# A change to a kernel

A Trainium2 kernel in Tile. Each change is traced through the code before it is run; then its result is given, and at the end why.

## The inputs

From the reference program:

~~~python
D_MODEL = 1024
BATCH = 1
SEQ = 1024
DEPTH = 1
GRID_W = 64
CTX_LEN = 256
D_MIX = D_MODEL
N_GROUPS = 4
D_GROUP = D_MIX // N_GROUPS
CONV_WIDTH = 31
FNET_HEADS = 4
FNET_HEAD_DIM = D_GROUP // FNET_HEADS
NA_HEADS = 4
NA_HEAD_DIM = D_GROUP // NA_HEADS
NA_WIN_ROWS = 8
NA_WIN_COLS = 16
NA_QBLOCK_COLS = 16
NA_KBLOCK_COLS = NA_QBLOCK_COLS + NA_WIN_COLS
SSM_GROUP_CH = 16
SSM_GROUPS = D_GROUP // SSM_GROUP_CH
SSM_STATE = 64
D_FF = 4 * D_MODEL
EPS = 1e-6
COLS_CONV = 2 * D_GROUP
COLS_FNET = D_GROUP
COLS_NA = 3 * D_GROUP
COLS_SSM = D_GROUP
IN_COLS = COLS_CONV + COLS_FNET + COLS_NA + COLS_SSM
kernel_name = "hybrid_parallel_group_dit_block"
_first_inputs = setup_inputs
_narrow_inputs = setup_inputs
~~~

The reference program's inputs, by name, type and shape:

~~~text
x: float32 [1, 1024, 1024]
c: float32 [1, 1024]
ctx: float32 [1, 256, 1024]
c_ctx: float32 [1024]
w_mod: float32 [1, 1024, 6144]
b_mod: float32 [1, 6144]
g_norm_mix: float32 [1, 1024]
w_in: float32 [1, 1024, 1792]
conv_w_dw: float32 [1, 31, 256]
conv_b_dw: float32 [1, 256]
conv_ln_g: float32 [1, 256]
conv_ln_b: float32 [1, 256]
conv_w_pw: float32 [1, 256, 256]
conv_b_pw: float32 [1, 256]
fnet_w: float32 [1, 256, 256]
fnet_b: float32 [1, 256]
na_rpb: float32 [1, 4, 15, 31]
ssm_a_re: float32 [1, 2, 16, 64]
ssm_a_im: float32 [1, 2, 16, 64]
ssm_log_dt: float32 [1, 2, 16]
ssm_b_re: float32 [1, 2, 16, 64, 16]
ssm_b_im: float32 [1, 2, 16, 64, 16]
ssm_c_re: float32 [1, 2, 16, 16, 64]
ssm_c_im: float32 [1, 2, 16, 16, 64]
ssm_d: float32 [1, 256]
ssm_w_glu: float32 [1, 256, 512]
ssm_b_glu: float32 [1, 512]
g_group: float32 [1, 1024]
w_out: float32 [1, 1024, 1024]
b_out: float32 [1, 1024]
g_norm_mlp: float32 [1, 1024]
w_ff1: float32 [1, 1024, 4096]
b_ff1: float32 [1, 4096]
w_ff2: float32 [1, 4096, 1024]
b_ff2: float32 [1, 1024]
g_final: float32 [1024]
~~~

## The kernel

This version passes the check below. Parts that the changes do not touch are left out, as marked.

~~~python
from contextlib import ExitStack
import numpy as np
import concourse.bass as bass
import concourse.tile as tile
from concourse import mybir
F32 = mybir.dt.float32
F32R = mybir.dt.float32r
I32 = mybir.dt.int32
AF = mybir.ActivationFunctionType
ALU = mybir.AluOpType
AX = mybir.AxisListType
PSUM = bass.MemoryType.PSUM
DRAM = bass.MemoryType.DRAM
P = 128
T = 1024
H = 512
TC = 256
EPS = 1e-6
# ... lines 19 to 25 stand in the diff
                  ("b_ff2", 8), ("g_group", 8), ("w_dw", 62), ("b_dw", 2),
                  ("ln_g", 2), ("ln_b", 2), ("b_pw", 2), ("b_fnet", 2), ("b_glu", 4),
                  ("ssm_d", 8), ("are", 16), ("aim", 16), ("cc", 16), ("g_final", 8), ("b_ff1", 32)):
    COLS[_name] = (_n, _w)
    _n += _w
NCOLS = _n
CST = {}
_n = 0
for _name, _w in (("ident", 128), ("bdc", 128), ("bds", 128), ("nidx", NQ), ("sel", 2), ("idk", 16),
                  ("rowm", 24), ("colm", 96)):
    CST[_name] = (_n, _w)
    _n += _w
NCST = _n
def ap(t, off, pat):
    return bass.AP(tensor=t.tensor, offset=t.offset + off, ap=[list(p) for p in pat])
def body(tc, A, out, dbg=None):
    nc = tc.nc
    V, S, G, PE, SP = nc.vector, nc.scalar, nc.gpsimd, nc.tensor, nc.sync
    dbg = dbg or {}
    X1 = 0
    SQ1 = V
    NG, NS, NM, NF, NA = False, False, True, False, True
    es = ExitStack()
    def open_pool(name, side=None, space=None, stack=None):
        kw = dict(name=name, bufs=1)
        if space is not None:
            kw["space"] = space
        if side is not None:
            kw["side"] = side
        if space is not DRAM:
            kw["reuse_waits"] = "tile"
        return (stack or es).enter_context(tc.tile_pool(**kw))
    def tap(name, src):
        if name in dbg:
            SP.dma_start(dbg[name], src)
    const = open_pool("const", "left")
    low = ExitStack()
    clow = open_pool("clow", "left", stack=low)
    wts = open_pool("wts", "left", stack=low)
    gv = open_pool("gv", "left", stack=low)
    hps = ExitStack()
    hp = open_pool("hp", "right", stack=hps)
    dram = open_pool("dram", space=DRAM)
    cur = {}
    def psum_phase(**tags):
        if cur:
            cur["stack"].close()
        cur["stack"] = ExitStack()
        cur["pool"] = open_pool("psum", space=PSUM, stack=cur["stack"])
        cur["tags"] = tags
    def ps_tile(tag, name, n=512):
        return cur["pool"].tile([P, n], F32, name=name, tag=tag, bufs=cur["tags"][tag])
    def mm_tile(name="mm"):
        return ps_tile("mm", name)
    def at_tile(name="at"):
        return ps_tile("at", name)
    def st_tile(name="st"):
        return ps_tile("st", name)
    psum_phase(mm=2, at=2, st=2, gv=1, gn=1)
    cols = clow.tile([P, NCOLS - 40], F32, name="cols")
    SP.dma_start(cols, A["cols"][:, 0:NCOLS - 40])
    colf = const.tile([P, 40], F32, name="colf")
    ident = const.tile([P, P], F32, name="ident")
    cst = clow.tile([P, NCST - P], F32, name="cst")
    def C(name, i=0, n=1):
        o, w = COLS[name]
        return cols[:, o + i:o + i + n]
    def CF(name, i=0, n=1):
        o, w = COLS[name]
        return colf[:, o - NCOLS + 40 + i:o - NCOLS + 40 + i + n]
    def K(name):
        o, w = CST[name]
        return cst[:, o - P:o - P + w]
    inv256 = clow.tile([P, P], F32, name="inv256")
    V.memset(inv256, 1.0 / 256)
    invc = const.tile([P, 2], F32, name="invc")
    V.memset(invc[:, 0:1], 1.0 / 1024)
    V.memset(invc[:, 1:2], 1.0 / 256)
    epsc = const.tile([P, 1], F32, name="epsc")
    V.memset(epsc, EPS)
# ... lines 106 to 113 left out
    S.activation(cth, cc, AF.Tanh, scale=0.5)
    V.scalar_tensor_tensor(sT[:, :, 0:2], cth.rearrange("p (k v) -> p k v", v=2), 1.0,
                           cc.rearrange("p (k v) -> p k v", v=2), ALU.add, ALU.mult)
    def gemv(pool, wm, n, place, pt=None):
        pg = (pt or st_tile)("pg")
        for k in range(8):
            q = k % 4
            PE.matmul(pg[32 * q:32 * q + 32, :n], sT[:, k, :], wm(k), start=k < 4, stop=k >= 4,
                      skip_group_check=True)
        rows = pool.tile([P, n], F32, name="gv_rows", tag="gv_rows", bufs=2)
        S.copy(rows, pg[:, :n])
# ... lines 125 to 129 left out
    def set_mod(t, k, src):
        V.tensor_scalar(mod[:, t, k, :src.shape[-1]], src, 0.5, C("b_mod", t * 8 + k), ALU.mult, ALU.add)
    def rsqrt(pool, src, n, scale=1.0):
        rt = lambda name, dt=F32: pool.tile([P, 4], dt, name=name, tag=name, bufs=2)[:, :n]
        x, f, t, g = rt("rx"), rt("rf"), rt("rt"), rt("rg", I32)
        V.tensor_scalar(x, src, scale, EPS, ALU.mult, ALU.add)
# ... lines 136 to 179 left out
        S.activation(hi, t, AF.Identity, bias=sh)
# ... lines 181 to 187 left out
    def load_w(src, lo_eng=None, name="w"):
        raw = wts.tile([P, 8, P], F32, name="wraw", tag="wraw", bufs=3)
        SP.dma_start(raw, src)
# ... lines 191 to 193 left out
        (lo_eng or G).tensor_tensor(lo, raw, hi.bitcast(F32), ALU.subtract)
        return hi, lo
    def mm3(o, pairs):
        n = len(pairs)
        for i, (sh, sl, mh, ml) in enumerate(pairs):
# ... lines 199 to 201 left out
    def split(dst_hi, dst_lo, src, lo_eng=None):
        S.activation(dst_hi, src, AF.Copy)
        (lo_eng or G).tensor_tensor(dst_lo, src, dst_hi.bitcast(F32), ALU.subtract)
    def group_norm_d(pool, g, src, dst):
        sq = [pool.tile([P, H], F32, name="gsq", tag="gsq", bufs=2) for _ in range(2)]
        for m in range(2):
            S.activation(sq[m], src[m], AF.Square)
        V.tensor_tensor(sq[0], sq[0], sq[1], ALU.add)
        rs = rstd_bc(pool, sq[0], H, 1, lambda name: ps_tile("gn", name), NG)
        for m in range(2):
            V.scalar_tensor_tensor(src[m], src[m], C("g_group", 2 * g + m), rs, ALU.mult, ALU.mult)
            SP.dma_start(dst[m], src[m])
# ... lines 214 to 232 left out
    def norm_x(hf, pb, k):
        a_, b_ = normchunk(p1, xt[hf][k], H, gsc[:, k, 0:1], mod[:, 0, k, 0:1], pb, "x", "h", hp)
        hh[hf].append(a_)
        hl[hf].append(b_)
# ... lines 237 to 245 left out
    def add_rstd(hf):
        pbs.append(sumsq(p1, xt[hf], H, (V, SQ1)[hf]))
        S.copy(pbs[hf], rstd_bc(p1, pbs[hf], H, 0, (mm_tile, at_tile)[hf], NS))
    load_x(0)
    SP.dma_start(ident, A["cst"][:, 0:P])
    for k in range(8):
# ... lines 252 to 255 left out
        gemv(p1, wm, 256, lambda b, src, k=k: set_mod(b, k, src))
        V.tensor_scalar(gsc[:, k, :], mod[:, 1, k, :], 1.0, C("g_mix", k), ALU.add, ALU.mult)
        if k < 3:
            cw[FIRST[k]] = load_w(A["w_in"][FIRST[k]], G)
# ... lines 260 to 272 left out
    def mods(n):
        for _ in range(n):
            i, rows = mod_state
            if i < MODS:
# ... lines 277 to 279 left out
                for k in range(8):
                    q = k % 4
                    PE.matmul(pg[32 * q:32 * q + 32, :], sT[:, k, :], wm[:, k, :], start=k < 4, stop=k >= 4,
                              skip_group_check=True)
            if rows is not None:
                t, k = divmod(i - 1, 8)
                c0 = 2 * P + 2 * (i - 1)
                PE.matmul(gvp[:, c0:c0 + 2], rows, K("sel"), start=True, stop=True, skip_group_check=True)
# ... lines 288 to 292 left out
            if i < MODS:
                mod_state[0], mod_state[1] = i + 1, gv.tile([P, P], F32, name="gv_rows", tag="gv_rows", bufs=2)
                S.copy(mod_state[1], pg)
    def x_steps(w, hf, done, tag="mm"):
        o = ps_tile(tag, "mm")
        for k in range(8):
            for i, (a_, b_) in enumerate(((w[0], hh), (w[0], hl), (w[1], hh))):
                PE.matmul(o, a_[:, k, :], b_[hf][k], start=k == 0 and i == 0, stop=k == 7 and i == 2)
# ... lines 301 to 309 left out
    def ev_ssm(m, hf, o):
        t = e2_tile("pS").rearrange("p (j c) -> p j c", j=8)
        S.copy(t[:, ::-1, :], o.rearrange("p (c j) -> p j c", j=8))
        S.dma_start(us_d[m * P:(m + 1) * P, :, 32 + hf * 64:96 + hf * 64], t)
    def ev_k(ti, hf, o):
        t = e2_tile("kt")
        S.copy(t, o)
        S.dma_start(k_d[(ti - 8) * P:(ti - 7) * P, TC + hf * H:TC + (hf + 1) * H], t)
    def ev_q(ti, hf, o):
        t = qt_[ti][:, hf * H:(hf + 1) * H]
        S.copy(t.rearrange("p (j r c) -> p j r c", j=4, c=16), o.rearrange("p (r j c) -> p j r c", j=4, c=16))
        S.dma_start(q_d[(ti - 6) * P:(ti - 5) * P, hf * H:(hf + 1) * H], t)
    def ev_u(ti, hf, o):
        t = e2_tile("ut")
        S.copy(t, o)
# ... lines 325 to 345 left out
    for m in range(2):
        o = c_tile(cw[12 + m])
        pC = xp.tile([P, 8, 32], F32, name="pC", tag="pC", bufs=1)
        S.copy(pC[:, ::-1, :], o[:, :TC].rearrange("p (c j) -> p j c", j=8))
        S.dma_start(us_d[m * P:(m + 1) * P, :, 0:32], pC)
    def k_ctx(ti):
        o = c_tile(cw[ti])
        kc = xp.tile([P, TC], F32, name="kc", tag="pC", bufs=1)
        S.copy(kc, o[:, :TC])
# ... lines 355 to 359 left out
    sp = open_pool("ssm", "right", stack=sset)
# ... lines 361 to 364 left out
    E_ = G
# ... lines 366 to 406 left out
    S.activation(sn, tau, AF.Sin, scale=TWO_PI)
    S.activation(s2, tau, AF.Sin, scale=PI_)
# ... lines 409 to 418 left out
    tt(mr, mr, cm, ALU.add)
    mi = pw_i[:, 1, :]
    zr, zi, iv, t0 = tn("zr"), tn("zi"), tn("iv"), tn("t0")
    tt(iv, are, are, ALU.mult)
    tt(t0, aim, aim, ALU.mult)
    tt(iv, iv, t0, ALU.add)
    V.reciprocal(iv, iv)
    tt(zr, mr, are, ALU.mult)
    tt(t0, mi, aim, ALU.mult)
    tt(zr, zr, t0, ALU.add)
    tt(zr, zr, iv, ALU.mult)
    tt(zi, mi, are, ALU.mult)
    tt(t0, mr, aim, ALU.mult)
    tt(zi, zi, t0, ALU.subtract)
    tt(zi, zi, iv, ALU.mult)
    def cmul(orr, oi, ar_, ai_, br_, bi_, shape, tg, eng, neg_i=False):
        def tmp_():
            if shape is None:
                return sp.tile([P, 2, 160], F32, name="cm", tag="ss", bufs=4).rearrange(
                    "p a b -> p (a b)")[:, :256].rearrange("p (a b) -> p a b", a=16)
            return tp.tile(shape, F32, name="cm", tag=tg, bufs=2)
        t1, t2 = tmp_(), tmp_()
        eng.tensor_tensor(t1, ai_, bi_, ALU.mult)
        eng.tensor_tensor(orr, ar_, br_, ALU.mult)
        eng.tensor_tensor(orr, orr, t1, ALU.subtract)
        eng.tensor_tensor(t2, ai_, br_, ALU.mult)
        eng.tensor_tensor(oi, ar_, bi_, ALU.mult)
        if neg_i:
            V.scalar_tensor_tensor(oi, oi, -1.0, t2, ALU.mult, ALU.subtract)
        else:
            eng.tensor_tensor(oi, oi, t2, ALU.add)
    def powstep(lo, n, base):
        bc = lambda t: t[:, base, None, :].to_broadcast([P, n, 16])
        cmul(pw_r[:, lo:lo + n, :], pw_i[:, lo:lo + n, :], bc(pw_r), bc(pw_i),
             pw_r[:, lo - base:lo - base + n, :], pw_i[:, lo - base:lo - base + n, :], [P, n, 16], f"pt{n}", E_)
    powstep(2, 1, 1)
    powstep(3, 2, 2)
    powstep(5, 4, 4)
    powstep(9, 1, 8)
    pa_r = sp.tile([P, 10, 16], F32, name="pa_r")
    pa_i = sp.tile([P, 10, 16], F32, name="pa_i")
    pb_r = sp.tile([P, 8, 16], F32, name="pb_r")
    pb_i = sp.tile([P, 8, 16], F32, name="pb_i")
    for dst, src in ((pa_r, pw_r), (pa_i, pw_i)):
        V.tensor_copy(dst[0:64], src[0:64])
        V.tensor_copy(dst[64:128], src[64:128, ::-1, :])
    for dst, src in ((pb_r, pw_r), (pb_i, pw_i)):
        V.tensor_copy(dst[0:64], src[0:64, 0:8, :])
        V.tensor_copy(dst[64:128], src[64:128, 7::-1, :])
    rho, th_h, th_l = [tn(n, sp) for n in ("rho", "thh", "thl")]
    th8 = tn("th8")
    tt(rho, Ee, Ee, ALU.mult)
    tt(rho, rho, rho, ALU.mult)
    tt(rho, rho, rho, ALU.mult)
    E_.tensor_scalar(th8, tau, 8.0, 1.0, ALU.mult, ALU.mult)
    frac(th8)
    E_.tensor_scalar(th_h, th8, 1536.0, 1536.0, ALU.add, ALU.subtract)
    tt(th_l, th8, th_h, ALU.subtract)
    bn = [sp.tile([P, 2, 160], F32, name="bn", tag="ss", bufs=4).rearrange("p a b -> p (a b)")[:, :256]
          for _ in range(2)]
    cn = sp.tile([P, 2, 256], F32, name="cn")
    for i in range(2):
        SP.dma_start(bn[i], A["bnat"][:, i, :])
    SP.dma_start(cn, A["cnat"])
    b3 = lambda t: t.rearrange("p (g m) -> p g m", g=16)
    bc16 = lambda t: t[:, :, None].to_broadcast([P, 16, 16])
    bb_r = sp.tile([P, 16, 16], F32, name="bb_r")
    bb_i = sp.tile([P, 16, 16], F32, name="bb_i")
    cmul(bb_r, bb_i, bc16(zr), bc16(zi), b3(bn[0]), b3(bn[1]), None, "ss", G)
    tst.close()
    bm = sp.tile([P, 2, 16, 32], F32, name="bm")
    G.memset(bm[:, :, :, 16:32], 0.0)
    G.tensor_copy(bm[:, 0, :, 0:16], bb_r)
    G.tensor_copy(bm[:, 1, :, 0:16], bb_i)
    GB = 2
    NB_ = 16 // GB
    fl = lambda t: t.rearrange("p g q -> p (g q)")
    v4 = lambda t: t.rearrange("p g (s m) -> p g s m", m=16)
    sp2 = open_pool("ssm2", "right", stack=sset)
    def tmp(name, w, tag):
# ... lines 499 to 506 stand in the diff
        pbx = lambda t: t[:, :, gs].rearrange("p j g -> p g j")[:, :, :, None].to_broadcast([P, GB, 8, 16])
        bbx = lambda t: t[:, gs, None, :].to_broadcast([P, GB, 8, 16])
        wn = [tms(f"wn{i}", P) for i in range(2)]
        t1, t2 = tms("ws1", P), tms("ws2", P)
        G.tensor_tensor(v4(wn[0]), pbx(pb_r), bbx(bb_r), ALU.mult)
        G.tensor_tensor(v4(t1), pbx(pb_i), bbx(bb_i), ALU.mult)
        V.tensor_tensor(wn[0], wn[0], t1, ALU.subtract)
# ... lines 514 to 520 stand in the diff
        G.tensor_tensor(v4(ca[:, 0]), pax(pa_r), cx(0), ALU.mult)
        G.tensor_tensor(v4(t1), pax(pa_i), cx(1), ALU.mult)
        G.tensor_tensor(ca[:, 0], ca[:, 0], t1, ALU.subtract)
        G.tensor_tensor(v4(ca[:, 1]), pax(pa_r), cx(1), ALU.mult)
        G.tensor_tensor(v4(t2), pax(pa_i), cx(0), ALU.mult)
# ... lines 526 to 536 stand in the diff
        V.scalar_tensor_tensor(kt_[:, 112:128], K("idk")[:32 * GB], C("ssm_d", b)[:32 * GB],
                               kt_[:, 112:128], ALU.mult, ALU.add)
        tz = sp.tile([P, GB, P], F32, name="tz", tag="tz", bufs=3)
        for g in range(GB):
            o_ = (g0 + g) * 240
            SP.dma_start(ap(kb, o_, [[3840, 16], [1, 240]]), kt_[32 * g:32 * g + 16, :])
            SP.dma_start(tz[:, g, :], ap(kb, o_, [[16, 8], [3840, 16], [1, 128]]))
        wt = sp.tile([P, GB, 2, P], F32, name="wt", tag="wt", bufs=3)
        pt = st_tile("pt")
        for g in range(GB):
# ... lines 547 to 553 stand in the diff
        for g in range(GB):
            S.activation(ph[:, g, :], K("nidx"), AF.Copy, scale=th_h[:, g0 + g:g0 + g + 1])
        V.tensor_scalar(fl(p2), fl(ph), MAGIC, MAGIC, ALU.add, ALU.subtract)
        V.tensor_tensor(fl(ph), fl(p2), fl(ph), ALU.subtract)
        for g in range(GB):
            V.scalar_tensor_tensor(ph[:, g, :], K("nidx"), th_l[:, g0 + g:g0 + g + 1], ph[:, g, :],
                                   ALU.mult, ALU.subtract)
        V.tensor_scalar(fl(p2), fl(ph), MAGIC, MAGIC, ALU.add, ALU.subtract)
        V.tensor_tensor(fl(ph), fl(p2), fl(ph), ALU.subtract)
        snt = sp2.tile([P, GB, NQ], F32, name="snt", tag="sn", bufs=2)
        cst_ = sp2.tile([P, GB, NQ], F32, name="cst_", tag="cs_", bufs=2)
        S.activation(fl(snt), fl(ph), AF.Sin, scale=-TWO_PI)
        S.activation(fl(p2), fl(ph), AF.Sin, scale=PI_)
# ... lines 567 to 573 stand in the diff
            SP.dma_start(U[:, g, 0:160], ap(us_d, (GB * b + g) * 16 * 1280, [[160, 8], [1280, 16], [1, 160]]))
        G.tensor_copy(U[:, :, 160:192], U[:, :, 0:32])
        Ss = sp2.tile([P, 2, GB, NQ], F32, name="Ss", tag="Ss", bufs=2)
        for g in range(GB):
            ps = at_tile("ps")
# ... lines 579 to 585 stand in the diff
        V.tensor_tensor(fl(r1), s_r, fl(cst_), ALU.mult)
        G.tensor_tensor(fl(r2), s_i, fl(snt), ALU.mult)
        V.tensor_tensor(fl(r3), s_i, fl(cst_), ALU.mult)
        G.tensor_tensor(fl(r4), s_r, fl(snt), ALU.mult)
        V.tensor_tensor(fl(r1), fl(r1), fl(r2), ALU.add)
# ... lines 591 to 600 stand in the diff
        G.tensor_tensor(h2_, Ss[:, 1, :, xs], snt[:, :, xs], ALU.mult)
        V.tensor_tensor(h3, Ss[:, 1, :, xs], cst_[:, :, xs], ALU.mult)
        G.tensor_tensor(h4, Ss[:, 0, :, xs], snt[:, :, xs], ALU.mult)
        V.tensor_tensor(h1, h1, h2_, ALU.subtract)
        V.tensor_tensor(h3, h3, h4, ALU.add)
        py = at_tile("py")
# ... lines 607 to 614 stand in the diff
            S.dma_start(ap(ys_d, (GB * b + g) * 16 * 1024, [[128, 8], [1024, 16], [1, 128]]), yt[:, g, :])
    ready = [ssm_setup(0) + ssm_tables(0)]
    for b in range(NB_):
        if b + 1 < NB_:
            ready.append(ssm_setup(b + 1) + ssm_tables(b + 1))
        ssm_main(b, *ready[b])
    tap("ys", ys_d)
    sset.close()
    mods(1)
    cw[9] = load_w(A["w_in"][9])
    for hf in range(2):
        ev_k(9, hf, x_tile(cw[9], hf))
    k_ctx(9)
    mods(0)
    for ti in (4, 5):
        w = load_w(A["w_in"][ti])
        for hf in range(2):
            ev_u(ti, hf, x_tile(w, hf))
            mods(2)
    wv = []
    for q in range(2):
        wv.append(load_w(A["w_v"][q]))
    wv = [[t.rearrange("p a b -> p (a b)").rearrange("p (k c) -> p k c", c=256) for t in w] for w in wv]
    for tb in range(10):
        o = mm_tile()
        pairs = []
        for k in range(8):
            if tb < 8:
                hf, b = divmod(tb, 4)
                a_, b_ = hh[hf][k][:, b * P:(b + 1) * P], hl[hf][k][:, b * P:(b + 1) * P]
            else:
                b = tb - 8
                a_, b_ = ch[k][:, b * P:(b + 1) * P], cl[k][:, b * P:(b + 1) * P]
            pairs.append((a_, b_, wv[k // 4][0][:, k % 4, :], wv[k // 4][1][:, k % 4, :]))
        mm3(o[:, :256], pairs)
        vt = xp.tile([P, 256], F32, name="vt", tag="vt", bufs=1)
        S.copy(vt, o[:, :256])
        if tb < 8:
            S.dma_start(v_d[tb * P:(tb + 1) * P, :], vt)
        else:
            S.dma_start(vc_d[(tb - 8) * P:(tb - 7) * P, :], vt)
    tap("v", v_d)
    cts.close()
    cs = ExitStack()
    cp = open_pool("conv", "left", stack=cs)
    vs = []
    for m in range(2):
        v = cp.tile([P, T + 30], F32, name=f"cv{m}")
        V.memset(v[:, 0:15], 0.0)
        V.memset(v[:, T + 15:T + 30], 0.0)
        vs.append(v)
    wdw = cp.tile([P, 62], F32, name="wdw")
    V.tensor_scalar(wdw, C("w_dw", 0, 62), 0.5, None, ALU.mult)
    def conv_in(m):
        w = load_w(A["w_in"][2 + m])
        gth = [cp.tile([P, H], F32, name="cth", tag="csq", bufs=2) for _ in range(2)]
        for hf in range(2):
            S.activation(gth[hf], x_tile(w, hf), AF.Tanh, scale=0.5)
        w = load_w(A["w_in"][m])
        for hf in range(2):
            V.scalar_tensor_tensor(vs[m][:, 15 + hf * H:15 + (hf + 1) * H], gth[hf], 1.0, x_tile(w, hf),
                                   ALU.add, ALU.mult)
    sh = open_pool("shared", "left", stack=cs)
    ka = open_pool("keys", "left", stack=cs)
    gl = ExitStack()
    gp = open_pool("glu", "left", stack=gl)
    q4 = lambda name, dt=F32: sh.tile([P, T], dt, name=name, tag="q4", bufs=9)
    norms = []
    conv_in(0)
    h2 = lambda t: t.rearrange("p (m c) -> p m c", m=2)
    gr = h2(q4("gr"))
    SP.dma_start(gr, A["w_glu"])
    gh, glo = h2(q4("gh", F32R)), h2(q4("glo", F32R))
    split(gh, glo, gr)
    bg = gp.tile([P, 4], F32, name="bg")
    V.tensor_scalar(bg, C("b_glu", 0, 4), 0.5, None, ALU.mult)
    yv = ap(ys_d, 0, [[T, P], [P * T, 2], [1, T]])
    for hf in range(2):
        sl = slice(hf * H, (hf + 1) * H)
        ysb = h2(q4("ysb"))
# ... lines 695 to 698 left out
        for m in range(2):
            og, oa = st_tile("og"), at_tile("oa")
            for o, c in ((og, 2 + m), (oa, m)):
                cs_ = slice(c * P, (c + 1) * P)
# ... lines 703 to 731 left out
    for m in range(2):
# ... lines 733 to 738 left out
        G.tensor_tensor(uo[m][:, 1:H], ut[m][:, 1:H], ut[m][:, T - 1:H:-1], ALU.subtract)
# ... lines 740 to 742 left out
    S.copy(z5, pz5[0:1, :256])
    Z = []
    for par in range(2):
        z = q4("Z").rearrange("p (q t c) -> p q t c", q=2, t=2)
        for q in range(2):
            pz = (at_tile, st_tile)[q]("pz")
            ts_ = slice(256 * q + par, 256 * q + 256, 2)
            for m in range(2):
                for i, (u, t) in enumerate(((ue, K("bdc")), (uo, K("bds")))):
                    PE.matmul(pz[:, i * 256 + m * P:i * 256 + (m + 1) * P], u[m][:, ts_], t, start=True, stop=True)
            S.copy(z[:, q].rearrange("p a b -> p (a b)"), pz)
        Z.append(z)
    fh, fl_, ws = [], [], []
    for m in range(2):
        ms = slice(m * P, (m + 1) * P)
        pp, pq = at_tile("pp"), st_tile("pq")
        for par in range(2):
            o = pp[:, 256 * par:256 * par + 256]
            for q in range(2):
                PE.matmul(o, Z[par][:, q, 0, ms], dft[0][:, 2 * par + q, :], start=q == 0, stop=par == 1 and q == 1,
                          skip_group_check=True)
            if par == 0:
                PE.matmul(o, z5[:, ms], altr[:, 0:256], start=False, stop=True, skip_group_check=True)
        for par in range(2):
            o = pq[:, 256 * par:256 * par + 255 + par]
            for q in range(2):
                PE.matmul(o, Z[par][:, q, 1, ms], dft[1][:, 2 * par + q, 0:255 + par], start=q == 0, stop=q == 1,
                          skip_group_check=True)
        for q in range(2):
            PE.matmul(pq[:, 255:256], Z[0][:, q, 0, ms], dft[1][:, q, 255:256], start=q == 0, stop=False,
                      skip_group_check=True)
        PE.matmul(pq[:, 255:256], z5[:, ms], altr[:, 256:257], start=False, stop=True, skip_group_check=True)
        ws.append((pp, pq))
    for m in range(2):
        pp, pq = ws[m]
        ws[m] = w = q4("ab")
        S.copy(w[:, 0:H], pp)
        S.copy(w[:, H:T], pq)
    for m in range(2):
        w = ws[m]
        a_, b_ = gp.tile([P, H], F32, name="fa", tag="gsq", bufs=2), gp.tile([P, H], F32, name="fb", tag="gsq", bufs=2)
        V.tensor_tensor(a_[:, 0:256], w[:, 0:256], w[:, 256:512], ALU.add)
        V.tensor_tensor(a_[:, 256:512], w[:, 0:256], w[:, 256:512], ALU.subtract)
        G.tensor_tensor(b_[:, 0:256], w[:, 512:768], w[:, 768:1024], ALU.add)
        V.tensor_tensor(b_[:, 256:512], w[:, 512:768], w[:, 768:1024], ALU.subtract)
        f = q4("ff")
        V.tensor_copy(f[:, 0:1], a_[:, 0:1])
        V.tensor_tensor(f[:, 1:256], a_[:, 1:256], b_[:, 0:255], ALU.subtract)
        V.tensor_copy(f[:, 256:257], b_[:, 511:512])
        V.tensor_tensor(f[:, 511:256:-1], a_[:, 257:512], b_[:, 256:511], ALU.add)
        V.tensor_copy(f[:, 512:513], a_[:, 256:257])
        G.tensor_tensor(f[:, 513:768], a_[:, 257:512], b_[:, 256:511], ALU.subtract)
        V.tensor_copy(f[:, 768:769], b_[:, 255:256])
        V.tensor_tensor(f[:, T - 1:768:-1], a_[:, 1:256], b_[:, 0:255], ALU.add)
# ... lines 797 to 801 left out
    for hf in range(2):
        sl = slice(hf * H, (hf + 1) * H)
        yf = q4("yf").rearrange("p (m c) -> p m c", m=2)
        for m in range(2):
            ms = slice(m * P, (m + 1) * P)
# ... lines 807 to 825 left out
    for jc in range(3):
        bts.append(ka.tile([P, 1024], F32, name=f"bt{jc}"))
        G.memset(bts[jc][:, 384:640], 0.0)
# ... lines 829 to 846 left out
        S.activation(qs, qr, AF.Copy, scale=-0.125)
# ... lines 848 to 855 left out
    def bias(n):
# ... lines 857 to 860 left out
        G.tensor_tensor(t, K("colm")[:, None, jc * 32:(jc + 1) * 32].to_broadcast([P, 12, 32]),
                        windows[n // 4][:, :, b0:b0 + 32], ALU.subtract)
        G.tensor_tensor(t, t, K("rowm")[:, rh * 12:rh * 12 + 12, None].to_broadcast([P, 12, 32]), ALU.add)
# ... lines 864 to 875 left out
    def tap_steps(m, hf):
# ... lines 877 to 883 left out
        S.activation(pacc, x(0), AF.Copy, scale=w(0))
        V.tensor_scalar(acc, x(NP_TAPS), w(NP_TAPS), C("b_dw", m), ALU.mult, ALU.add)
        done = 1
        for n, k in enumerate(range(NP_TAPS + 1, 31)):
            if done < NP_TAPS and done * (30 - NP_TAPS) <= n * NP_TAPS:
                t = cp.tile([P, H], F32, name="ptmp", tag="csq", bufs=2)
                S.activation(t, x(done), AF.Copy, scale=w(done))
                G.tensor_tensor(pacc, pacc, t, ALU.add)
# ... lines 892 to 909 left out
    psum_phase(S=2, T=1, mm=1, ch=1)
# ... lines 911 to 947 left out
    def w_steps(g, hf):
        for q in range(2):
# ... lines 950 to 955 left out
            for kk in range(4):
                k = 4 * q + kk
                o = spare.pop(0) if spare else mm_tile()
                for c in range(2):
                    hi, lo = gt_[g, hf, c]
                    for i, (a_, b_) in enumerate(((wh, hi), (wh, lo), (wl, hi))):
                        PE.matmul(o, a_[:, 2 * kk + c, :], b_, start=c == 0 and i == 0, stop=c == 1 and i == 2)
# ... lines 963 to 994 left out
    def ln_steps(hf):
        sl = slice(hf * H, (hf + 1) * H)
# ... lines 997 to 1001 left out
        PE.matmul(mu, inv256, sm, start=True, stop=True)
# ... lines 1003 to 1023 left out
        for m in range(2):
            o = ch_tile("cpw")
            ms = slice(m * P, (m + 1) * P)
# ... lines 1027 to 1070 left out
    def scores(n):
# ... lines 1072 to 1079 left out
        xk = slice(3 * TC * rh, 3 * TC * rh + TC)
        s_ = ps_tile("S", "p_s", 1024)[:, 128 + side * 128:768 + side * 128]
# ... lines 1082 to 1085 left out
        PE.matmul(sl_, q_, kv(kh), start=True, stop=False, skip_group_check=True)
        PE.matmul(sl_, q_, kv(kl), start=False, stop=True, skip_group_check=True)
        PE.matmul(sx, q_, kh[:, xk], start=True, stop=False, skip_group_check=True)
        PE.matmul(sx, q_, kl[:, xk], start=False, stop=True, skip_group_check=True)
# ... lines 1090 to 1092 left out
        S.activation(pr_, pr_, AF.Exp, scale=-1.0, bias=st_[:, j:j + 1], accum_out=st_[:, 4 + j:5 + j])
# ... lines 1094 to 1100 left out
    def transposes(n):
# ... lines 1102 to 1105 left out
        S.copy(ptt, pT[:, :640])
        state["t", n] = ptt
    def values(n):
# ... lines 1109 to 1111 left out
        for i in range(5):
            ii = i if hd % 2 == 0 else (i - 2) % 5
            rv = vw[:, ii, h_:h_ + 64] if ii < 3 else vcx[:, ii - 3, hd * 64:hd * 64 + 64]
            PE.matmul(po[:, j * 64:j * 64 + 64], ptt[:, i * P:(i + 1) * P], rv,
                      start=i == 0, stop=i == 4, skip_group_check=True)
# ... lines 1117 to 1131 left out
    def mod_steps():
        for i in range(mod_state[0], 32, 2):
# ... lines 1134 to 1140 left out
            for q in range(2):
                for k in range(8):
                    c = k % 4
                    PE.matmul(pg[32 * c:32 * c + 32, q * P:(q + 1) * P], sT[:, k, :], wm[q][:, k, :], start=k < 4,
                              stop=k >= 4, skip_group_check=True)
            for q in range(2):
                rows.append(gv.tile([P, P], F32, name="gv_rows", tag="gv_rows", bufs=2))
                S.copy(rows[q], pg[:, q * P:(q + 1) * P])
# ... lines 1149 to 1163 left out
    for c, at in enumerate((LN0, LN1, NA0, MOD)):
# ... lines 1165 to 1216 left out
        two = [ps_tile("S", "oh", 1024) for _ in range(2)]
# ... lines 1218 to 1271 left out
    ES, EP = V, G
# ... lines 1273 to 1275 left out
    def w_split(a):
# ... lines 1277 to 1279 left out
        G.tensor_tensor(lo, a, hi.bitcast(F32), ALU.subtract)
# ... lines 1281 to 1289 left out
    def mm3w(o, w, i, m, start, stop):
        for j, (a_, m_) in enumerate(((w[0], m[0]), (w[0], m[1]), (w[1], m[0]))):
            PE.matmul(o, a_[:, i, :], m_, start=start and j == 0, stop=stop and j == 2, skip_group_check=True)
    def f_tile():
        return fin.tile([P, H], F32, name="ft", tag="ft", bufs=4)
    def act(t, f, src=None):
        S.activation(t, t if src is None else src, AF.Relu, bias=CF("b_ff1", f))
# ... lines 1297 to 1351 left out
    class Pieces:
# ... lines 1353 to 1356 left out
        def add(self, key, mm, post=None):
            self.seq.append((key, mm, post))
        def emit(self, ahead):
            keys = list(dict.fromkeys(k for k, _, _ in self.seq))
            at = {}
            for i, (k, _, _) in enumerate(self.seq):
                at.setdefault(k, i)
            for i, (k, mm, post) in enumerate(self.seq):
# ... lines 1365 to 1368 left out
                for d, fn in enumerate(post or ()):
# ... lines 1370 to 1379 left out
    def q_pieces(u):
# ... lines 1381 to 1414 left out
        def new(i, bank_):
            ts[i] = f_tile()
            S.copy(ts[i], bank_)
        def more(i, bank_, also=None):
# ... lines 1419 to 1513 left out
    with tc.manual_schedule(engines={mybir.EngineType.PE}):
# ... lines 1515 to 1527 left out
        bank = [at_tile("cv") for _ in range(4)]
# ... lines 1529 to 1531 left out
        after = es.enter_context(ExitStack())
# ... lines 1533 to 1535 left out
        c3 = combine(G, lambda k: wf.tile([P, 4, P], F32, name="ws", tag="ws", bufs=1).rearrange("p a b -> p (a b)"), ((b22, ALU.subtract, b12),), cb_t)
# ... lines 1537 to 1554 left out
    def final(hf, c0, n, acc):
        pb = rstd_bc(last, acc, n, 0, at_tile, NF)
        rb = last.tile([P, H], F32, name="rb", tag="rb", bufs=2)[:, :n]
        S.copy(rb, pb[:, :n])
        for k in range(8):
# ... lines 1560 to 1562 left out
            else:
                S.activation(x, x, AF.Copy, scale=CF("g_final", k))
                G.tensor_tensor(x, x, rb, ALU.mult)
# ... lines 1566 to 1568 left out
    for p in range(4):
        if p > 1:
            raw2_load(4 * NU2 - 4 + p)
        w = [t1_t().rearrange("p (a b) -> p a b", a=4) for _ in range(2)]
        split(*w, raw2[4 * NU2 - 4 + p][:, 0:4])
        ws.append(w)
    todo = []
    for hf, c0, n in SEGS:
        acc = last.tile([P, H], F32, name="acc", tag="sqa", bufs=2)[:, :n]
        for k in range(8):
            ff2(mm_tile("f2"), k, hf, ws[k // 2], units[NU2 - 1], c0, n)
            x = X[hf][k][:, c0:c0 + n]
            if k == 0:
                S.activation(acc, x, AF.Square)
            else:
                sq = last.tile([P, H], F32, name="sq", tag="nt", bufs=3)[:, :n]
                S.activation(sq, x, AF.Square)
                V.tensor_tensor(acc, acc, sq, ALU.add)
        if todo:
            final(*todo.pop())
        todo.append((hf, c0, n, acc))
    final(*todo.pop())
    cur["stack"].close()
    es.close()
def _colv(v):
    return np.ascontiguousarray(v.reshape(-1, P).T)
def ssm_d(d):
    o = np.zeros((2, 2, 32, 8), np.float32)
    o[:, :, :16] = d.reshape(8, 2, 16).transpose(1, 2, 0)
    return o.reshape(P, 8)
def prep(inp):
    a = {k: np.asarray(v) for k, v in inp.items()}
    A = {}
    fm = lambda v: v.reshape(8, P, -1).transpose(1, 0, 2)
    A["xT"] = fm(a["x"][0].T)
    A["ctxT"] = fm(a["ctx"][0].T)
    wm = a["w_mod"][0].reshape(8, P, 6, 8, P)
    A["wmodA"] = wm[:, :, 0:2].transpose(3, 1, 0, 2, 4).reshape(8, P, 8, 256)
    A["wmodB"] = wm[:, :, 2:6].transpose(2, 3, 1, 0, 4).reshape(32, P, 8, P)
    tl = lambda w: w.reshape(8, P, -1, P).transpose(2, 1, 0, 3)
    A["w_outk"] = tl(a["w_out"][0])
    A["w_in"] = tl(a["w_in"][0])
    A["w_v"] = a["w_in"][0][:, 10 * P:12 * P].reshape(2, 4, P, 256).transpose(0, 2, 1, 3).reshape(2, P, 8, P)
    A["w_out"] = a["w_out"][0].reshape(4, 2, P, 2, 4, P).transpose(0, 3, 2, 4, 1, 5).reshape(8, P, 8, P)
    A["w_ff1"] = tl(a["w_ff1"][0])
    A["w_ff2"] = a["w_ff2"][0].reshape(16, 2, P, 4, 2, P).transpose(0, 3, 2, 4, 1, 5).reshape(16, 4, P, 4, P)
    two = lambda w: w.reshape(2, P, -1).transpose(1, 0, 2)
    A["w_pw"] = two(a["conv_w_pw"][0])
    A["w_fnet"] = two(a["fnet_w"][0])
    A["w_glu"] = two(a["ssm_w_glu"][0])
    dp = lambda v: v.transpose(0, 2, 1).reshape(P, 16)
    cols = {
        "b_mod": _colv(a["b_mod"][0]), "g_mix": _colv(a["g_norm_mix"][0]), "g_mlp": _colv(a["g_norm_mlp"][0]),
        "g_final": _colv(a["g_final"]), "b_out": _colv(a["b_out"][0]), "b_ff1": _colv(a["b_ff1"][0]),
        "b_ff2": _colv(a["b_ff2"][0]), "g_group": _colv(a["g_group"][0]),
        "w_dw": a["conv_w_dw"][0].T.reshape(2, P, 31).transpose(1, 0, 2).reshape(P, 62),
        "b_dw": _colv(a["conv_b_dw"][0]), "ln_g": _colv(a["conv_ln_g"][0]), "ln_b": _colv(a["conv_ln_b"][0]),
        "b_pw": _colv(a["conv_b_pw"][0]), "b_fnet": _colv(a["fnet_b"][0]), "b_glu": _colv(a["ssm_b_glu"][0]),
        "ssm_d": ssm_d(a["ssm_d"][0]),
        "are": dp(a["ssm_a_re"][0]), "aim": dp(a["ssm_a_im"][0]),
        "cc": np.stack([_colv(a["c"][0]), _colv(a["c_ctx"])], axis=2).reshape(P, 16),
    }
    A["cols"] = np.concatenate([cols[n] for n in COLS], axis=1)
    A["log_dt"] = a["ssm_log_dt"][0]
    bn = lambda v: v[0].transpose(0, 2, 1, 3).reshape(P, 256)
    cn = lambda v: v[0].transpose(0, 3, 1, 2).reshape(P, 256)
    A["bnat"] = np.stack([bn(a["ssm_b_re"]), bn(a["ssm_b_im"])], axis=1)
    A["cnat"] = np.stack([cn(a["ssm_c_re"]), cn(a["ssm_c_im"])], axis=1)
    rp = np.pad(a["na_rpb"][0], ((0, 0), (4, 4), (16, 17)))
    A["rpb"] = np.stack([rp[:, 7 - r:23 - r, 15 - c:63 - c] for r in range(8) for c in range(16)], axis=1)
    A = {k: np.ascontiguousarray(v, dtype=np.float32) for k, v in A.items()}
    A.update(shape_constants())
    return A
def shape_constants():
    c = {}
    k = np.arange(64)
    ang = 2 * np.pi * ((k[:, None] * k[None, :]) % 64) / 64
    bd = np.zeros((2, P, P))
    for i in range(2):
        s = slice(64 * i, 64 * i + 64)
# ... lines 1649 to 1656 stand in the diff
            sel[32 * q + v, v] = 1
    idk = np.zeros((P, 16))
    for q in range(4):
        idk[32 * q:32 * q + 16] = np.eye(16)
    rowm = np.full((8, 16, 2, 12), 1e30)
    colm = np.full((8, 16, 3, 32), 1e30)
    for rh in range(2):
        for r in range(8):
            r0 = min(max(8 * rh + r - 4, 0), 8) - 4 * rh
            rowm[r, :, rh, r0:r0 + 8] = 0
    for jc, (q0, kc0) in enumerate(((0, 0), (16, 8), (48, 32))):
        for cq in range(16):
            c0 = min(max(q0 + cq - 8, 0), 48) - kc0
            colm[:, cq, jc, c0:c0 + 16] = 0
    c["cst"] = np.concatenate([np.eye(P), bd[0], bd[1], nidx, sel, idk, rowm.reshape(P, 24), colm.reshape(P, 96)], axis=1)
    d = np.zeros((4, 2, P, 256))
    tk = np.arange(256).reshape(2, P, 1)
    for i in range(2):
        n = 2 * tk + i
        d[i] = np.cos(2 * np.pi * (n * np.arange(256) % 1024) / 1024)
        d[2 + i] = np.sin(2 * np.pi * (n * np.arange(1, 257) % 1024) / 1024)
    d[2, :, :, 255] = np.cos(np.pi * (tk[:, :, 0] % 2))
    c["dft"] = d.transpose(2, 0, 1, 3).reshape(P, 8, 256)
    c["alt"] = (1 - 2 * (np.arange(257) % 2))[None, :]
    return {k: np.ascontiguousarray(v, dtype=np.float32) for k, v in c.items()}
def kernel(**inputs):
    import concourse.bacc as bacc
    from concourse.bass_utils import run_bass_kernel_spmd
    A = prep(inputs)
    nc = bacc.Bacc("TRN2", target_bir_lowering=False, num_devices=1)
    aps = {k: nc.dram_tensor("in_" + k, v.shape, F32, kind="ExternalInput").ap() for k, v in A.items()}
    out = nc.dram_tensor("out_0", (P, 8, T), F32, kind="ExternalOutput").ap()
    with tile.TileContext(nc, schedule_with_timeline_sim=True) as tc:
        body(tc, aps, out)
    r = run_bass_kernel_spmd(nc, [{"in_" + k: v for k, v in A.items()}], core_ids=[0])
    o = np.asarray(r.results[0]["out_0"])
    return np.ascontiguousarray(o.transpose(2, 1, 0).reshape(1, T, 1024))
~~~

## The check

Each version is built for the chip and then run in the instruction-level simulator with its race detector on. The run must end, and the outputs must be finite and agree with the reference within bounds. A version can fail by a data race, a semaphore race, a deadlock, NaN or inf, wrong values, a read of memory that it has not written, or a refusal by the build. The simulator fills memory that was never written with NaN and refuses most reads of bytes that still belong to an earlier tile. Tile gives a tile its slot at its first write; tiles of one tag take their slots in the order in which the code first writes them, while other ready work may be reordered; a deadlock over slots is found when the kernel is built.

## Change 1, to the kernel above

~~~diff
--- before.py
+++ after.py
@@ -19,7 +19,7 @@
 MAGIC = 12582912.0
 TWO_PI = 6.2831845
 PI_ = 3.14159225
-NQ = 190
+NQ = 159
 COLS = {}
 _n = 0
 for _name, _w in (("b_mod", 48), ("g_mix", 8), ("g_mlp", 8), ("b_out", 8),
@@ -499,8 +499,9 @@
         return sp2.tile([P, GB, w], F32, name=name, tag=tag, bufs=2)
     def tms(name, w):
         return sp.tile([P, GB, w], F32, name=name, tag="ss", bufs=4)
-    cx_ = sp.tile([P, 2, GB, 240], F32, name="cx_")
-    G.memset(cx_, 0.0)
+    cxs = [sp.tile([P, 2, GB, 272], F32, name=f"cx{i}") for i in range(3)]
+    for t in cxs:
+        G.memset(t, 0.0)
     def ssm_setup(b):
         g0 = GB * b
         gs = slice(g0, g0 + GB)
@@ -514,7 +515,8 @@
         G.tensor_tensor(v4(wn[1]), pbx(pb_r), bbx(bb_i), ALU.mult)
         G.tensor_tensor(v4(t2), pbx(pb_i), bbx(bb_r), ALU.mult)
         V.tensor_tensor(wn[1], wn[1], t2, ALU.add)
-        ca = sp.tile([P, 2, GB, 160], F32, name="ca", tag="ca", bufs=3)
+        ca = sp.tile([P, 2, GB, 160], F32, name="ca", tag="ca", bufs=1)
+        cx_ = cxs[b % 3]
         pax = lambda t: t[:, :, gs].rearrange("p s g -> p g s")[:, :, :, None].to_broadcast([P, GB, 10, 16])
         cx = lambda i: b3(cn[:, i, :])[:, gs, None, :].to_broadcast([P, GB, 10, 16])
         t1, t2 = tms("cs1", 160), tms("cs2", 160)
@@ -526,11 +528,11 @@
         V.scalar_tensor_tensor(ca[:, 1], ca[:, 1], -1.0, t2, ALU.mult, ALU.subtract)
         pk = st_tile("pk")
         fw, bw = slice(0, 64), slice(64, 128)
-        S.copy(cx_[fw, :, :, 112:240], ca[fw, :, :, 0:128])
-        S.copy(cx_[bw, :, :, 0:128], ca[bw, :, :, 32:160])
+        S.copy(cx_[fw, :, :, 128:272], ca[fw, :, :, 0:144])
+        S.copy(cx_[bw, :, :, 0:144], ca[bw, :, :, 16:160])
         for g in range(GB):
             for i in range(2):
-                PE.matmul(pk[32 * g:32 * g + 32, 0:240], bm[:, i, g0 + g, :], cx_[:, i, g, :],
+                PE.matmul(pk[32 * g:32 * g + 32, 0:240], bm[:, i, g0 + g, :], cx_[:, i, g, 16:256],
                           start=i == 0, stop=i == 1, skip_group_check=True)
         kt_ = sp.tile([32 * GB, 240], F32, name="kt_", tag="kt_", bufs=2)
         S.copy(kt_, pk[:32 * GB, :240])
@@ -547,7 +549,7 @@
             for i in range(2):
                 PE.transpose(pt[:, (2 * g + i) * P:(2 * g + i + 1) * P], wn[i][:, g, :], ident)
         S.copy(wt.rearrange("p a b c -> p (a b c)"), pt[:, :2 * GB * P])
-        return ca, tz, wt
+        return cx_, tz, wt
     def ssm_tables(b):
         g0 = GB * b
         ph, p2 = [sp2.tile([P, GB, NQ], F32, name=n, tag=n, bufs=1) for n in ("ph", "p2")]
@@ -567,7 +569,7 @@
         S.activation(fl(cst_), fl(p2), AF.Square)
         V.tensor_scalar(fl(cst_), fl(cst_), -2.0, 1.0, ALU.mult, ALU.add)
         return snt, cst_
-    def ssm_main(b, ca, tz, wt, snt, cst_):
+    def ssm_main(b, cx_, tz, wt, snt, cst_):
         g0 = GB * b
         U = sp2.tile([P, GB, 192], F32, name="U", tag="U", bufs=2)
         for g in range(GB):
@@ -579,7 +581,8 @@
             for i in range(2):
                 for d in range(2):
                     PE.matmul(ps[64 * d:64 * d + 64, i * NQ:(i + 1) * NQ], wt[:, g, i, 64 * d:64 * d + 64],
-                              U[:, g, 2 * d:2 * d + NQ], start=True, stop=True, skip_group_check=True)
+                              U[:, g, 191:191 - NQ:-1] if d else U[:, g, 0:NQ], start=True, stop=True,
+                              skip_group_check=True)
             S.copy(Ss[:, :, g, :], ps[:, :2 * NQ].rearrange("p (i q) -> p i q", i=2))
         s_r, s_i = fl(Ss[:, 0]), fl(Ss[:, 1])
         r1, r2, r3, r4 = [tmp(f"ro{i}", NQ, t) for i, t in enumerate(("ra", "rc", "rb", "rc"))]
@@ -591,10 +594,8 @@
         V.tensor_tensor(fl(r3), fl(r3), fl(r4), ALU.subtract)
         for i, src in ((0, r1), (1, r3)):
             for g in range(GB):
-                f_, b_ = slice(0, 64), slice(64, 128)
                 r_ = rho[:, g0 + g:g0 + g + 1].to_broadcast([P, NQ])
-                V.tensor_tensor_scan(Ss[f_, i, g, :], r_[f_], src[f_, g, :], 0.0, ALU.mult, ALU.add)
-                V.tensor_tensor_scan(Ss[b_, i, g, ::-1], r_[b_], src[b_, g, ::-1], 0.0, ALU.mult, ALU.add)
+                V.tensor_tensor_scan(Ss[:, i, g, :], r_, src[:, g, :], 0.0, ALU.mult, ALU.add)
         xs = slice(31, 159)
         h1, h2_, h3, h4 = [tmp(f"hr{i}", P, t) for i, t in enumerate(("ra", "rc", "rb", "rc"))]
         V.tensor_tensor(h1, Ss[:, 0, :, xs], cst_[:, :, xs], ALU.mult)
@@ -607,8 +608,9 @@
         for g in range(GB):
             o = py[:, g * P:(g + 1) * P]
             PE.matmul(o, tz[:, g, :], U[:, g, 32:160], start=True, stop=False)
-            PE.matmul(o, ca[:, 0, g, 16:144], h1[:, g, :], start=False, stop=False)
-            PE.matmul(o, ca[:, 1, g, 16:144], h3[:, g, :], start=False, stop=True)
+            for i, h in enumerate((h1, h3)):
+                PE.matmul(o, cx_[:, i, g, 144:272], h[:, g, :], start=False, stop=False)
+                PE.matmul(o, cx_[:, i, g, 0:128], h[:, g, ::-1], start=False, stop=i == 1)
         yt = tmp("yt", P, "yt")
         S.copy(fl(yt), py[:, :GB * P])
         for g in range(GB):
@@ -1649,8 +1651,7 @@
         bd[0, s, s] = np.cos(ang) / 256
         bd[1, s, s] = np.sin(ang) / 256
     nidx = np.zeros((P, NQ))
-    nidx[:64] = np.arange(NQ)
-    nidx[64:] = NQ - 1 - np.arange(NQ)
+    nidx[:] = np.arange(NQ)
     sel = np.zeros((P, 2))
     for q in range(4):
         for v in range(2):
~~~

### Trace

1. Hunks in order.
- `NQ` 190 → 159: width of `nidx`, `ph`, `p2`, `snt`, `cst_`, `Ss`, `ro*`, and the PSUM slices of `ps`.
- `cx_` [P,2,2,240] becomes three tiles `cxs` [P,2,2,272] in pool `sp`, each with `G.memset`.
- `ca` goes to `bufs=1`; `cx_ = cxs[b % 3]`.
- The two `S.copy` into `cx_` are widened to 144 columns; the `pk` matmul reads `cx_[..., 16:256]`.
- `ssm_setup` returns `cx_`, and `ssm_main` takes it.
- The `ps` matmul for d=1 reads `U[:, g, 191:191 - NQ:-1]`.
- Two half-partition scans become one forward scan over 128 partitions.
- The `py` group: two matmuls with `ca` become four with `cx_`, two of them reading `h[:, g, ::-1]`.
- `nidx` is ascending on all partitions.

2. Space. Old: `cx_` 2·2·240·4 = 3840 B, `ca` 3·2560 = 7680 B, sum 11520 B. New: `cxs` 3·4352 = 13056 B, `ca` 2560 B, sum 15616 B, so `sp` grows 4096 B. The NQ tiles shrink by 31 columns, 248 B per [P,2,NQ] tile: `ph`, `p2` 496 B; `sn`, `cs_` 992 B; `Ss` 2·496 = 992 B; tags `ra`, `rb`, `rc` 6·248 = 1488 B; `cst` 124 B. That is about 4092 B less, so the net growth is near zero. In PSUM, `2 * NQ` = 318 fits the 512 columns of `ps`.

3. Names of `cxs`. Do the three tiles share one slot in a `bufs=1` pool? They carry the names `cx0`, `cx1`, `cx2`. The tiles `cv{m}` and `bt{jc}` are kept live together in the same way. With distinct names there are three slots, and each is wholly written by its `G.memset` before any read.

4. `ca` with one slot. Its last readers are now the two `S.copy` lines inside the same `ssm_setup`; `ssm_main` no longer names it. Setup b+1 first writes `ca` after those copies of setup b. Those copies need `ca(b)` and the readers of `cxs[b % 3]` from batch b−3. Those readers are in setup(b−3) and main(b−3), traced earlier and independent of `ca(b)`. No cycle forms.

5. Rotation of `cxs`. The trace order is setup0, setup1, main0, setup2, main1, setup3, and so on. Setup0 writes cx0, setup1 cx1, setup2 cx2. Setup3 rewrites cx0 after main0 was traced. Middle trip: setup5 writes cx2 while main4 uses cx1. Last trip: setup7 writes cx1, whose previous reader main4 was traced earlier, and main7 reads cx1. The tiles are persistent, so Tile orders each rewrite after the traced reads. The regions `fw 0:128` and `bw 144:272` are never rewritten and stay zero.

6. The `pk` matmul. Old forward rows: columns 112:240 held `ca` 0:128, the rest zero. New window 16:256, with window column j = cx column j+16. Forward: j=112 is cx 128 = `ca` 0, j=239 is cx 255 = `ca` 127, and j<112 is zero. Backward: cx c = `ca` c+16, so j=0 is `ca` 32 and j=127 is cx 143 = `ca` 159; j≥128 is zero. Both halves equal the old operand.

7. Stationary operands of `py`. `cx_[:, i, g, 144:272]`: forward rows give `ca` 16:144, backward rows are zero. `cx_[:, i, g, 0:128]`: forward rows are zero, backward rows give `ca` 16:144. Their sum covers the old `ca[:, i, g, 16:144]`, with each half paired to its own column order. Each is 128 columns of fp32 in SBUF.

8. Forward half of the scan. The input is `U[:, g, 0:159]`, with phase index q as before. The slice `xs = slice(31, 159)` reads scan columns up to 158, and a forward scan there depends only on columns 0..158. Cutting 190 to 159 drops only unread columns.

9. Backward half. Old: column q held the product with `U[2+q]`, q = 0..189, that is U 2..191. The scan ran from q=189 downward, with phase 189−q. New: `191:32:-1` gives U 191..33, 159 columns, so column q' holds `U[191−q']`. The correspondence is q' = 189−q. The new phase q' equals the old 189−q, and the ascending scan from q'=0 is the old descending scan from q=189. The old output column t read q = 31+t, that is q' = 158−t. New `h[j]` is q' = 31+j, and the reversed read gives j = 127−t, so q' = 158−t. At t=0, q'=158 (U 33); at t=127, q'=31 (U 160). The values match. U 0:160 is written by the DMA and 160:192 by `G.tensor_copy`, so no unwritten byte is read.

10. The single scan. Its inputs `r_` and `src[:, g, :]` both start at partition 0, so the Trainium skill's warning in "VectorE: DVE Perf Modes" about two SBUF inputs starting in different quadrants does not apply. The output `Ss` is rewritten after its readers r1..r4, as before. The removed scans carried no manual waits.

11. PSUM group in `py`. For g=0 the columns are 0:128: `start=True`, four accumulating matmuls, and `stop=i == 1` only on the last. For g=1 the columns are 128:256, with a new `start=True` issued after group 0's final matmul. The Trainium skill's "PSUM — Partial Sum Buffer" states that matmuls complete in program order and that the first-matmul flag clears bits, not data. Group 0's result therefore survives, and `S.copy(fl(yt), ...)` reads both. All five matmuls of a group write the same 128 partitions and columns.

12. New operand form: a negative step on the moving operand, in `U[:, g, 191:32:-1]` and `h[:, g, ::-1]`. Is it legal on TensorE? The Trainium skill's "SBUF — State Buffer" says every engine's operand is a start address with element step and count pairs, and it records a backward step on VectorE. For the moving operand of a matmul it does not say. The passing code uses a step-2 stationary operand and negative steps on the other engines, which shows only that the pattern is expressible. Both ranges lie inside their tiles: U 33..191 of 192, h 0..127 of 128. The element offsets are 4-byte aligned and dim 0 is unchanged. No printed line refuses the form, and none proves it.

13. Weighing. The index algebra closes in steps 6 to 9, slot use in steps 3 to 5, and accumulation in step 11. No fault follows from the printed lines. The remaining possibility is a build refusal of the reversed moving operand from step 12. The riskiest new access is `h[:, g, ::-1]` against `cx_[:, i, g, 0:128]`. Its values are closed by `xs = slice(31, 159)` together with the zeros from `G.memset(t, 0.0)`. The forecast is that the version passes.

Verdict before the run: it passes the check (chance of passing: 80 in 100).

### Result

The version passed the check. It also gave the right result on a Trainium2 chip.

## Why change 1 passed

A near version failed with a data race:

~~~text
PsumBankConflict: PSUM bank conflict (core 0): PE WRITE(py_1310) and the earlier PE WRITE(py_1310) both use PSUM bank 4, partitions 0-31, and nothing orders them: the earlier instruction is PE instruction #462 and engine PE is only synchronized with PE instructions through #451. PSUM collision: two Tensor Engine matmuls from different row tiles (stationary operands at SBUF partitions 0 and 64, tiling mode 64x128) write the same PSUM bank quadrant (partitions 0-127 and 0-127) without ordering. The PE array runs different row tiles of one tiling mode concurrently; on trn2 this is NRT error 1004 (PSUM_COLLISION) at 4 or more fp32 columns per matmul and silently wrong sums at 1-2 columns.
[cut]
~~~

From that version to this one (the hunks that bear on the fault; 3 others are left out):

~~~diff
--- before.py
+++ after.py
@@ -500,6 +500,7 @@
     def tms(name, w):
         return sp.tile([P, GB, w], F32, name=name, tag="ss", bufs=4)
-    cx_ = sp.tile([P, 2, GB, 240], F32, name="cx_")
-    G.memset(cx_, 0.0)
+    cxs = [sp.tile([P, 2, GB, 272], F32, name=f"cx{i}") for i in range(3)]
+    for t in cxs:
+        G.memset(t, 0.0)
     def ssm_setup(b):
         g0 = GB * b
@@ -527,9 +529,9 @@
         pk = st_tile("pk")
         fw, bw = slice(0, 64), slice(64, 128)
-        S.copy(cx_[fw, :, :, 112:240], ca[fw, :, :, 0:128])
-        S.copy(cx_[bw, :, :, 0:128], ca[bw, :, :, 32:160])
+        S.copy(cx_[fw, :, :, 128:272], ca[fw, :, :, 0:144])
+        S.copy(cx_[bw, :, :, 0:144], ca[bw, :, :, 16:160])
         for g in range(GB):
             for i in range(2):
-                PE.matmul(pk[32 * g:32 * g + 32, 0:240], bm[:, i, g0 + g, :], cx_[:, i, g, :],
+                PE.matmul(pk[32 * g:32 * g + 32, 0:240], bm[:, i, g0 + g, :], cx_[:, i, g, 16:256],
                           start=i == 0, stop=i == 1, skip_group_check=True)
         kt_ = sp.tile([32 * GB, 240], F32, name="kt_", tag="kt_", bufs=2)
@@ -607,7 +609,7 @@
             o = py[:, g * P:(g + 1) * P]
             PE.matmul(o, tz[:, g, :], U[:, g, 32:160], start=True, stop=False)
-            for d, (p_, c_) in enumerate(((slice(0, 64), slice(None)), (slice(64, 128), slice(None, None, -1)))):
-                for i, h in enumerate((h1, h3)):
-                    PE.matmul(o, ca[p_, i, g, 16:144], h[p_, g, c_], start=False, stop=d == 1 and i == 1)
+            for i, h in enumerate((h1, h3)):
+                PE.matmul(o, cx_[:, i, g, 144:272], h[:, g, :], start=False, stop=False)
+                PE.matmul(o, cx_[:, i, g, 0:128], h[:, g, ::-1], start=False, stop=i == 1)
         yt = tmp("yt", P, "yt")
         S.copy(fl(yt), py[:, :GB * P])
~~~

The weakest place is the `py` group. The forward states (partitions 0:64) need `h` in ascending column order and the backward states (64:128) need it reversed, yet both add into `o`, partitions 0-127 of one bank.

The near version split by partition, `ca[p_, i, g, 16:144]` with `h[p_, g, c_]`. That gives stationary operands at SBUF partitions 0 and 64, the two row tiles its message names on `py_1310`. The deciding rule is in the message and in the Trainium skill's "PSUM — Partial Sum Buffer": different row tiles of one tiling mode must not write one bank quadrant unordered. Both give error 1004 at 4 or more fp32 columns, and these matmuls write 128.

The passing version keeps every operand at 128 partitions: `cx_[:, i, g, 144:272]` against `h[:, g, :]`, and `cx_[:, i, g, 0:128]` against `h[:, g, ::-1]`. No row tile arises, so program order on TensorE is enough. The unwanted half adds zero: `G.memset(t, 0.0)` clears each tile, and the copies write only `cx_[fw, :, :, 128:272]` and `cx_[bw, :, :, 0:144]`. Both windows hold `ca` 16:144 on their live half.

The original kernel was safe the same way, through its full-height `ca[:, 0, g, 16:144]`. The chip run, not the simulator pass, shows that the reversed moving operand works there.

The trace in hindsight. The forecast was right. Steps 7 and 11 decided it: zero-padded full-height operands and one accumulation group at a time. Step 11 cited program order without naming row tiles, the exception that the near version hit, so that risk was closed only implicitly, by step 7's operands.



Step 12's doubt about negative steps on the moving operand is settled: the build accepted them and the chip gave the right result. Step 2 had no absolute total, and its savings lie in `sp2` and `clow` while `sp` grows; the build settles the fit. Step 3 inferred separate slots from `cv{m}` and `bt{jc}` in the passing code; the pass confirms it.

To carry over. When a change makes two partition halves of a contraction need different moving operands, check whether the matmuls into one PSUM bank quadrant start at different SBUF partitions, since unordered row tiles of one tiling mode collide. Full-height operands avoid this, provided the unused half of the stationary tile is zeroed and never rewritten.
